# A change to a kernel

A Trainium2 kernel in raw Bass. Each change is traced through the code before it is run; then its result is given, and at the end why.

## The inputs

From the reference program:

~~~python
D_MODEL = 1024
BATCH = 1
SEQ = 256
DEPTH = 2
N_MIXERS = 2
N_META = 16
GDN_HEADS = 8
GDN_HEAD_DIM = 128
GDN_WIDTH = GDN_HEADS * GDN_HEAD_DIM
GDN_CONV = 4
CHUNK = 64
META_PAD = (-N_META) % CHUNK
SC_WIDTH = D_MODEL
SC_CONV = 3
D_FF = 2816
FFN_CONV = 3
N_LAYERS_A = (DEPTH + 1) // 2
N_LAYERS_B = DEPTH // 2
ALPHA = (2.0 * DEPTH) ** 0.25
BETA_INIT = (8.0 * DEPTH) ** -0.25
LN_EPS = 1e-5
RMS_EPS = 1e-6
L2_EPS = 1e-6
DEPTH_2 = 1
FOURIER_GROUPS = 4
FOURIER_WIDTH = D_MODEL // 2
FOURIER_GROUP_DIM = FOURIER_WIDTH // FOURIER_GROUPS
MLA_HEADS = 8
QK_NOPE_DIM = 64
QK_ROPE_DIM = 32
V_HEAD_DIM = (D_MODEL // 2) // MLA_HEADS
Q_LORA_RANK = 384
KV_LORA_RANK = 256
Q_BLOCK = 128
ROPE_THETA = 10000.0
NORM_EPS = 1e-6
N_ADA = 9
W_IN_COLS = FOURIER_WIDTH + Q_LORA_RANK + KV_LORA_RANK + QK_ROPE_DIM + 2 * D_MODEL
SPLIT_1 = FOURIER_WIDTH
SPLIT_2 = SPLIT_1 + Q_LORA_RANK
SPLIT_3 = SPLIT_2 + KV_LORA_RANK
SPLIT_4 = SPLIT_3 + QK_ROPE_DIM
_drawn_inputs = setup_inputs
def setup_inputs(seed=0):
    out = dict(first_inputs(seed))
    for name, value in second_inputs(seed + 1).items():
        if name != "x":
            out[name + "_2"] = value
    return out
def setup_inputs(seed=0):
    import zlib
    import numpy as np
    out = dict(_drawn_inputs(seed))
    spreads = {}
    factors = {'a_norm': 8.0,
     'ada_b_2': 4.644,
     'ffn1_norm_2': 8.0,
     'mix_norm_2': 8.0,
     'q_norm_2': 8.0,
     'w_q_up_2': 8.0,
     'kv_norm_2': 8.0,
     'w_kv_up_2': 4.573,
     'w_mla_out_2': 4.599,
     'ffn2_norm_2': 64.0,
     'final_norm_2': 8.847}
    for name, (base, spread) in spreads.items():
        noise = np.random.default_rng([zlib.crc32(name.encode()), seed]).standard_normal(out[name].shape)
        drawn = base * np.exp(spread * noise) if base else spread * noise
        out[name] = __import__('jax').numpy.asarray(drawn.astype(out[name].dtype))
    for name, factor in factors.items():
        out[name] = (out[name] * factor).astype(out[name].dtype)
    return out
~~~

## The kernel

This version passes the check below. Parts that the changes do not touch are left out, as marked.

~~~python
from contextlib import ExitStack
import numpy as np
import concourse.bass as bass
from concourse import mybir
F32 = mybir.dt.float32
F32R = mybir.dt.float32r
I32 = mybir.dt.int32
ALU = mybir.AluOpType
ACT = mybir.ActivationFunctionType
AX = mybir.AxisListType
P = 128
D = 1024
KT = D // P
SEQ = 256
META = 16
TOK = SEQ + META
D_FF = 2816
FT = D_FF // P
HEADS = 8
NBLK = 2 * HEADS + 1
MB = NBLK - 1
GROUPS = [(0, 4), (4, 4), (8, 4), (12, 4), (16, 1)]
ALPHA = (2.0 * 2) ** 0.25
LN_EPS, RMS_EPS, L2_EPS, NORM_EPS = 1e-5, 1e-6, 1e-6, 1e-6
SM_SCALE = 96 ** -0.5
PI_IN = float(np.nextafter(np.float32(np.pi), np.float32(0)))
TWO_PI = (6.28125, 0.0019350051879882812, 3.019916050e-7)
LEVELS = 7
N_A = 262
N_F0 = 260
N_B = 258
N_F1 = 256
SLOTS = 4
SLOT_BLOCKS = FT // 2
U_V, U_Z = 2 * KT, 3 * KT
U_FIRST, U_NEXT = (U_V, U_V + 1, U_V + 2), U_V + 3
class Phase:
    def __init__(self, name, first, units, blocks):
        self.name, self.first, self.units, self.blocks = name, first, units, blocks
def plan():
    first, out = 0, []
    for name, units, blocks in [
        ("a_in", 32, KT), ("a_out", 8, KT), ("up0", 2 * FT, KT), ("down0", 16, SLOT_BLOCKS),
        ("b_cx", 16, KT), ("b_gate", 8, KT), ("b_out", 8, KT), ("up1", 2 * FT, KT), ("down1", 16, SLOT_BLOCKS),
        ("up2", 2 * FT, KT), ("down2", 16, SLOT_BLOCKS), ("mix", 48, KT),
        ("up3", 2 * FT, KT), ("down3", 16, SLOT_BLOCKS),
    ]:
# ... lines 48 to 50 left out
PHASES = plan()
PH = {p.name: p for p in PHASES}
UNITS = PHASES[-1].first + PHASES[-1].units
BLOCKS_AFTER = {p.name: q.blocks for p, q in zip(PHASES, PHASES[1:])}
ADA_OPS = 9 * KT
ADA_AT = {"up0": 0, "down0": FT, "b_cx": FT + 16, "b_gate": FT + 24, "up1": FT + 28}
CONV_AT = {"up0": 0, "b_cx": FT, "up1": FT + KT}
GATE_AT = {"up0": 0, "up1": FT, "up2": 2 * FT, "up3": 3 * FT}
LATE_AT = {"up2": 0, "up3": FT}
Y_AT = {0: 0, 1: KT, 2: 2 * KT, 3: 3 * KT, 5: 4 * KT, 7: 5 * KT}
N_SH = SEQ + 2
HID_AT = {"up0": 0, "b_gate": FT, "up1": FT + KT, "up2": 2 * FT + KT, "up3": 3 * FT + KT}
SUMS_AT = {i: i * KT for i in range(8)}
X_LAT, X_UF, X_GA, X_Q, X_K, X_V, X_GB, X_GC, X_FO, X_MO, X_OUT = 1, 6, 10, 14, 17, 19, 20, 28, 32, 36, 40
RHS_AT = {"x": 0, "gdn": 8, "ln0": 16, "ln1": 24, "ln2": 32, "rms0": 40, "rms1": 48, "rms2": 56}
C_IDENT, C_MEAN, C_ONES, C_CAUSAL, C_CAUSAL_META, C_SAME_META, C_LEVEL = range(7)
C_PAIR = C_LEVEL
N_CONST = C_LEVEL + LEVELS
# ... lines 69 to 73 left out
V_ACONV = _place(24 * 4)
V_FCONV = _place(2 * FT * 3)
V_BCONV = _place(KT * 3)
V_LN = _place(8 * KT)
V_ANORM = _place(1)
V_ALOG = _place(NBLK)
V_DT = _place(NBLK)
V_HEAD = _place(HEADS)
V_C = _place(KT)
V_ADAB = _place(9 * KT)
V_NORM = _place(4 * KT)
V_QN = _place(3)
V_KVN = _place(2)
V_INVF = _place(1)
V_SIGN = _place(1)
N_VEC = _at
def build(nc, io):
    ctx = ExitStack()
    with ctx:
        sem = lambda name: ctx.enter_context(nc.semaphore(name))
# ... lines 94 to 104 left out
        hf = new("hf", [P, KT, TOK])
        xb_at = spot[0]
        xb = new("xb", [P, KT, TOK])
        hhi = new("hhi", [P, KT, TOK], F32R)
        hlo_at = spot[0]
        hlo = new("hlo", [P, KT, TOK], F32R)
        sqb = at("sqb", [P, KT, TOK], F32, hlo_at)
        arena = spot[0]
        ahi = new("ahi", [P, FT, N_F0], F32R)
        alo = new("alo", [P, FT, N_F0], F32R)
# ... lines 115 to 117 left out
        tb = new("tb", [P, 2, TOK])
        ab = new("ab", [P, 2, TOK])
        sb = new("sb", [P, 2, TOK])
        cm = new("cm", [P, N_CONST, P])
        vec = new("vec", [P, N_VEC])
        small = new("small", [P, 512])
# ... lines 124 to 171 left out
        ps = [ctx.enter_context(nc.psum_tensor(f"ps{i}", [P, 512], F32)) for i in range(8)]
# ... lines 173 to 175 left out
        unit_done = sem("unit_done")
        tiles_read = sem("tiles_read")
# ... lines 178 to 181 left out
        f_tap, f_conv, f_gate, hid_hi, hid_ready = sem("f_tap"), sem("f_conv"), sem("f_gate"), sem("hid_hi"), sem("hid_ready")
        mean_mm, xc_ready, sq_ready, var_mm, y_ready, hf_ready = (sem(n) for n in ("mean_mm", "xc_ready", "sq_ready", "var_mm", "y_ready", "hf_ready"))
        sum_ready, guess_ready, eps_ready = sem("sum_ready"), sem("guess_ready"), sem("eps_ready")
        dve_step, act_step = sem("dve_step"), sem("act_step")
        out_done = sem("out_done")
        sums = sb[:, 1, :]
        ident = cm[:, C_IDENT, :]
        ones = cm[:, C_ONES, :]
        def v1(i):
            return vec[:, i:i + 1] if isinstance(i, int) else vec[:, bass.ds(i, 1)]
# ... lines 192 to 207 left out
        def eps_of(eps):
            c = 316 + (eps == RMS_EPS)
            return small[:, c:c + 1]
        def ln_shift(i):
            return lambda m: col(V_LN + (2 * i + 1) * KT + m)
        def ln_gain(i):
            return lambda m: col(V_LN + 2 * i * KT + m)
# ... lines 215 to 225 left out
        def split_hi(act, t, s, blocks):
            if not blocks:
                return
            act.wait_ge(raw_loaded[s], t * 16 + 16)
            if not isinstance(t, int) or t:
                act.wait_ge(unit_done, t * SLOTS + (s + 1 - SLOTS))
            nc.scalar.activation(whi[:, s, 0:blocks * P], raw[:, s, 0:blocks * P], ACT.Copy).then_inc(hi_split, 1)
        def split_lo(dve, t, s, blocks):
            if not blocks:
                return
            dve.wait_ge(hi_split, t * SLOTS + (s + 1))
            nc.vector.tensor_tensor(wlo[:, s, 0:blocks * P], raw[:, s, 0:blocks * P],
                                    whi[:, s, 0:blocks * P], ALU.subtract).then_inc(lo_split, 1)
        def steps(eng, phase, body):
            t0, n = phase.first // SLOTS, phase.units // SLOTS
            after = BLOCKS_AFTER.get(phase.name, 0)
            whole = n if after == phase.blocks else n - 1
            with eng.Fori(0, whole) as i:
                body(i + t0, i, phase.blocks)
            if whole < n:
                body(n - 1 + t0, n - 1, after)
        def bcast(row, n):
            return row.unsqueeze(1).to_broadcast([P, n, row.shape[-1]])
# ... lines 249 to 255 left out
            def after(self, n=None):
                self.eng.wait_ge(self.s, self.n if n is None else n)
# ... lines 258 to 301 left out
        def _(act):
# ... lines 303 to 398 left out
            act.wait_ge(o_read, 5)
            nc.scalar.activation(ex[:], ot[:], ACT.Square).then_inc(sq_gdn, 1)
            a_z(U_Z + 6)
            a_z(U_Z + 7)
            for h in range(HEADS):
                act.wait_ge(og_ready, h + 1)
                nc.scalar.activation(hhi[:, h, 0:N_A], ogb[:, h, :], ACT.Copy).then_inc(rhs_hi, 1)
            def act_splits(phase):
                def body(t, i, blocks):
                    for s in range(SLOTS):
                        split_hi(act, t + 1, s, blocks)
                steps(act, phase, body)
            def act_hidden(name, n, taps=None):
                def body(t, i, blocks):
                    for p in range(2):
                        s0, s1 = 2 * p, 2 * p + 1
                        j = i * 2 + p
                        act.wait_ge(unit_done, t * SLOTS + (s0 + 1))
                        if taps is not None:
                            c = j + CONV_AT[name]
                            nc.scalar.activation(tb[:, p, 0:n], ps[s0][:, 0:n], ACT.Copy, scale=col(j * 3 + taps)).then_inc(f_tap, 1)
                            split_hi(act, t + 1, s0, blocks)
                            act.wait_ge(f_conv, c * 2 + 2)
                            nc.scalar.activation(sb[:, p, 0:n], tb[:, p, 0:n], ACT.Silu).then_inc(f_gate, 1)
                        else:
                            nc.scalar.activation(sb[:, p, 0:n], ps[s0][:, 0:n], ACT.Silu).then_inc(f_gate, 1)
                            split_hi(act, t + 1, s0, blocks)
                        split_hi(act, t + 1, s1, blocks)
                        act.wait_ge(tiles_read, t * SLOTS + (SLOTS + s0 + 2))
                        nc.scalar.activation(ahi[:, j, 0:n], ab[:, p, 0:n], ACT.Copy).then_inc(hid_hi, 1)
                steps(act, PH[name], body)
            def act_square(m, n, src):
                nc.scalar.activation(sqb[:, m, 0:n], src[:, m, 0:n], ACT.Square).then_inc(sq_ready, 1)
            def act_norm(i, n, eps, shift, version=None, src=None, ready=None):
                mine(nc.scalar.activation(small[:, 314:315], eps_of(eps), ACT.Abs_reciprocal_sqrt))
                if src is not None:
                    for m in range(KT):
                        ready(m)
                        act_square(m, n, src)
                act.wait_ge(var_mm, i + 1)
                nc.scalar.activation(ab[:, 0, 0:n], ps[5][:, 0:n], ACT.Abs_reciprocal_sqrt, bias=eps_of(eps)).then_inc(guess_ready, 1)
                if version:
                    for m in range(KT):
                        act.wait_ge(y_ready, Y_AT[i] + m + 1)
                        nc.scalar.activation(hhi[:, m, 0:n], xb[:, m, 0:n], ACT.Identity, bias=shift(m)).then_inc(rhs_hi, 1)
                if i < 4:
                    for m in range(KT):
                        act.wait_ge(y_ready, Y_AT[i] + m + 1)
                        nc.scalar.activation(hf[:, m, 0:n], xb[:, m, 0:n], ACT.Identity, bias=shift(m)).then_inc(hf_ready, 1)
            def act_ln(i, n, version=None):
                act_norm(i, n, LN_EPS, ln_shift(i), version, xb, lambda m: act.wait_ge(xc_ready, i * KT + m + 1))
            def act_late_norm(i, which, version, ready, squares, left):
                for m in range(KT):
                    ready(m)
                    if m == 0:
                        nc.scalar.activation(hhi[:, :, SEQ:N_SH], shifts(which), ACT.Copy)
                    nc.scalar.activation(hhi[:, m, 0:SEQ], hf[:, m, 0:SEQ], ACT.Copy, scale=a_of(which)(m)).then_inc(rhs_hi, 1)
                for m in left:
                    nc.scalar.activation(squares[:, m, 0:SEQ], hf[:, m, 0:SEQ], ACT.Square).then_inc(sq_ready, 1)
                mine(nc.scalar.activation(small[:, 314:315], eps_of(RMS_EPS), ACT.Abs_reciprocal_sqrt))
                act.wait_ge(var_mm, i + 1)
                nc.scalar.activation(ab[:, 0, 0:SEQ], ps[5][:, 0:SEQ], ACT.Abs_reciprocal_sqrt, bias=eps_of(RMS_EPS)).then_inc(guess_ready, 1)
            def act_hidden_late(name):
                def body(t, i, blocks):
                    for p in range(2):
                        s0, s1 = 2 * p, 2 * p + 1
                        j = i * 2 + p
                        split_hi(act, t + 1, s0, blocks)
                        act.wait_ge(late_g, j + (LATE_AT[name] + 1))
                        nc.scalar.activation(sb[:, p, 0:SEQ], tb[:, p, 0:SEQ], ACT.Silu, bias=small[:, 302 + p:303 + p]).then_inc(f_gate, 1)
                        split_hi(act, t + 1, s1, blocks)
                        act.wait_ge(tiles_read, t * SLOTS + (SLOTS + s0 + 2))
                        nc.scalar.activation(ahi[:, j, 0:SEQ], ab[:, p, 0:SEQ], ACT.Copy).then_inc(hid_hi, 1)
                steps(act, PH[name], body)
            def act_down_squares(name, i):
                def body(t, j, blocks):
                    for s in range(0, SLOTS, 2):
                        for k in range(2):
                            split_hi(act, t + 1, s + k, blocks)
                        m = j * 2 + s // 2
                        act.wait_ge(tiles_read, t * SLOTS + (SLOTS + s + 2))
                        nc.scalar.activation(sqb[:, m, 0:SEQ], hf[:, m, 0:SEQ], ACT.Square).then_inc(sq_ready, 1)
                steps(act, PH[name], body)
            act.wait_ge(eps_ready, 1)
            nc.scalar.activation(small[:, 300:308], vec[:, V_C:V_C + KT], ACT.Silu).then_inc(c_ready, 1)
            act_splits(PH["a_out"])
            act_ln(0, N_A, "ln0")
            act_hidden("up0", N_F0, V_FCONV)
            act_splits(PH["down0"])
            act_ln(1, N_F0, "ln1")
            def b_cx(t, i, blocks):
                for p in range(2):
                    act.wait_ge(unit_done, t * SLOTS + (2 * p + 1))
                    act.wait_ge(tiles_read, t * SLOTS + (2 * p + SLOTS))
                    nc.scalar.activation(tb[:, p, 0:N_F0], ps[2 * p][:, 0:N_F0], ACT.Copy).then_inc(f_tap, 1)
                    split_hi(act, t + 1, 2 * p, blocks)
                    split_hi(act, t + 1, 2 * p + 1, blocks)
            def b_gate(t, i, blocks):
                for s in range(SLOTS):
                    split_hi(act, t + 1, s, blocks)
                    act.wait_ge(tiles_read, t * SLOTS + (SLOTS + s + 1))
                    nc.scalar.activation(ahi[:, i * SLOTS + s, 0:N_B], ab[:, s % 2, 0:N_B], ACT.Copy).then_inc(hid_hi, 1)
            steps(act, PH["b_cx"], b_cx)
            steps(act, PH["b_gate"], b_gate)
            act_splits(PH["b_out"])
            act_ln(2, N_B, "ln2")
            act_hidden("up1", N_F1, V_FCONV + FT * 3)
            act_splits(PH["down1"])
            act_ln(3, N_F1)
            MIX = PH["mix"]
            M0 = MIX.first // SLOTS
# ... lines 510 to 620 left out
        def _(dve):
            mine = Steps(dve, dve_step)
            def step(instruction):
                mine(instruction)
                mine.after()
# ... lines 626 to 635 left out
            R = slice(64, 96)
# ... lines 637 to 819 left out
            for h in range(HEADS):
                rhs_rest("gdn", h, ogb[:, h, :], N_A)
            def dve_ada(o, r):
                dve.wait_ge(ld_ada[r], (o // 2) * 16 + 16)
                dve.wait_ge(ada_done, o + 1)
                a_ = acc[:, o // KT, :] if isinstance(o, int) else acc[:, bass.ds(o // KT, 1), :].rearrange("p a n -> p (a n)")
                nc.vector.scalar_tensor_tensor(a_, ring[:, r, :], small[:, bass.ds(o + 440, 1)], a_, ALU.mult, ALU.add).then_inc(ada_done, 1)
            def dve_residual(name, n, off):
                phase = PH[name]
                per = 2 if phase.blocks == SLOT_BLOCKS else 1
                def rest(t, i, s, blocks):
                    for j in range(per):
                        split_lo(dve, t + 1, s + j, blocks)
                def body(t, i, blocks, last=False):
                    for s in range(0, SLOTS, per):
                        m = i * (SLOTS // per) + s // per
                        dve.wait_ge(unit_done, t * SLOTS + (s + per))
                        nc.vector.scalar_tensor_tensor(xb[:, m, 0:n], hf[:, m, off:off + n], ALPHA, ps[s][:, 0:n],
                                                       ALU.mult, ALU.add).then_inc(tiles_read, per)
                        dve.wait_ge(tiles_read, t * SLOTS + (SLOTS + s + per))
                        nc.vector.tensor_tensor(sums[:, 0:n], sums[:, 0:n], xb[:, m, 0:n], ALU.add).then_inc(sum_ready, 1)
                        if not last or s < SLOTS - per:
                            rest(t, i, s, blocks)
                            if name in ADA_AT:
                                for j in range(2):
                                    dve_ada(i * 4 + (ADA_AT[name] + s + j), j)
                step(nc.vector.memset(sums[:, 0:n], 0.0))
                t0, k = phase.first // SLOTS, phase.units // SLOTS
                with dve.Fori(0, k - 1) as i:
                    body(i + t0, i, phase.blocks)
                body(k - 1 + t0, k - 1, BLOCKS_AFTER[name], last=True)
                return lambda: rest(k - 1 + t0, k - 1, SLOTS - per, BLOCKS_AFTER[name])
            def dve_hidden(name, n, taps=None):
                def body(t, i, blocks):
                    for p in range(2):
                        s0, s1 = 2 * p, 2 * p + 1
# ... lines 856 to 869 left out
                        if name in ADA_AT:
                            dve_ada(i * 2 + (ADA_AT[name] + p), p)
                        dve.wait_ge(hid_hi, j + (HID_AT[name] + 1))
                        nc.vector.tensor_tensor(alo[:, j, 0:n], ab[:, p, 0:n], ahi[:, j, 0:n], ALU.subtract).then_inc(hid_ready, 1)
                        split_lo(dve, t + 1, s1, blocks)
                steps(dve, PH[name], body)
            def dve_norm(i, n, src, eps, gain, shift, version=None, dst=None, meanwhile=None):
                if i < 4:
                    dve.wait_ge(mean_mm, i + 1)
                    for m in range(KT):
                        nc.vector.tensor_tensor(xb[:, m, 0:n], xb[:, m, 0:n], ps[4][:, 0:n], ALU.subtract).then_inc(xc_ready, 1)
                if meanwhile:
                    meanwhile()
                dve.wait_ge(guess_ready, i + 1)
                v_, y_, t_ = tb[:, 0, 0:n], ab[:, 0, 0:n], sb[:, 0, 0:n]
                step(nc.vector.tensor_tensor(t_, y_, y_, ALU.mult))
                step(nc.vector.scalar_tensor_tensor(v_, ps[5][:, 0:n], eps, t_, ALU.add, ALU.mult))
                step(nc.vector.scalar_tensor_tensor(y_, v_, 3.0, y_, ALU.subtract, ALU.mult))
                dst = xb if dst is None else dst
                for m in range(KT):
                    nc.vector.scalar_tensor_tensor(dst[:, m, 0:n], src[:, m, 0:n], gain(m), y_, ALU.mult, ALU.mult).then_inc(y_ready, 1)
                if version:
                    for m in range(KT):
                        dve.wait_ge(rhs_hi, RHS_AT[version] + m + 1)
                        nc.vector.scalar_tensor_tensor(hlo[:, m, 0:n], xb[:, m, 0:n], shift(m), hhi[:, m, 0:n],
                                                       ALU.add, ALU.subtract).then_inc(rhs_ready, 1)
            def dve_ln(i, n, version=None, meanwhile=None):
                dve_norm(i, n, xb, LN_EPS, ln_gain(i), ln_shift(i), version, meanwhile=meanwhile)
            for i in range(4):
                mine(nc.vector.tensor_scalar(vec[:, V_LN + 2 * i * KT:V_LN + (2 * i + 1) * KT], vec[:, V_LN + 2 * i * KT:V_LN + (2 * i + 1) * KT],
                                             -0.5, None, ALU.mult))
            mine(nc.vector.tensor_scalar(vec[:, V_NORM + 3 * KT:V_NORM + 4 * KT], vec[:, V_NORM + 3 * KT:V_NORM + 4 * KT], -0.5, None, ALU.mult))
            step(nc.vector.tensor_scalar(vec[:, V_QN:V_QN + 5], vec[:, V_QN:V_QN + 5], -0.5, None, ALU.mult))
            dve.wait_ge(c_ready, 1)
            step(nc.vector.tensor_copy(small[:, 440:512].rearrange("p (n k) -> p n k", k=KT), bcast(small[:, 300:308], 9)))
            rest_of_splits = dve_residual("a_out", N_A, TOK - N_A)
            dve_ln(0, N_A, "ln0", meanwhile=rest_of_splits)
            dve_hidden("up0", N_F0, V_FCONV)
            rest_of_splits = dve_residual("down0", N_F0, N_A - N_F0)
            dve_ln(1, N_F0, "ln1", meanwhile=rest_of_splits)
            for j in range(2):
                dve_ada(ADA_AT["b_cx"] - 2 + j, j)
# ... lines 912 to 929 left out
            def b_gate(t, i, blocks):
                for s in range(SLOTS):
# ... lines 932 to 935 left out
                    if s % 2:
                        dve_ada(i * 2 + (ADA_AT["b_gate"] + s // 2), s // 2)
                    dve.wait_ge(hid_hi, m + (HID_AT["b_gate"] + 1))
                    nc.vector.tensor_tensor(alo[:, m, 0:N_B], ab[:, s % 2, 0:N_B], ahi[:, m, 0:N_B], ALU.subtract).then_inc(hid_ready, 1)
            steps(dve, PH["b_cx"], b_cx)
            dve.wait_ge(tiles_read, SLOTS + PH["b_gate"].first)
            steps(dve, PH["b_gate"], b_gate)
            rest_of_splits = dve_residual("b_out", N_B, N_F0 - N_B)
            dve_ln(2, N_B, "ln2", meanwhile=rest_of_splits)
            dve_hidden("up1", N_F1, V_FCONV + FT * 3)
            rest_of_splits = dve_residual("down1", N_F1, N_B - N_F1)
            dve_ln(3, N_F1, meanwhile=rest_of_splits)
            MIX = PH["mix"]
            M0 = MIX.first // SLOTS
# ... lines 950 to 1120 left out
        def _(pe):
            def unit(t, s, blocks, n, rhi, rlo, out=None, first=True, last=True, k0=0, k_wait=None):
                pe.wait_ge(lo_split, t * SLOTS + (s + 1))
                if first:
                    pe.wait_ge(tiles_read, t * SLOTS + (s + 1))
                out = ps[s][:, 0:n] if out is None else out
                for k in range(blocks):
                    if k_wait is not None:
                        k_wait(k)
                    w = slice(k * P, (k + 1) * P)
                    nc.tensor.matmul(out, whi[:, s, w], rhi(k0 + k), start=first and k == 0, stop=False)
                    nc.tensor.matmul(out, whi[:, s, w], rlo(k0 + k), start=False, stop=False)
                    ins = nc.tensor.matmul(out, wlo[:, s, w], rhi(k0 + k), start=False, stop=last and k == blocks - 1)
                ins.then_inc(unit_done, 1)
            def first_step(t, n, version, norm=None):
                for s in range(2):
                    pe.wait_ge(lo_split, t * SLOTS + s + 1)
                    pe.wait_ge(tiles_read, t * SLOTS + s + 1)
                    for k in range(KT):
                        if s == 0:
                            pe.wait_ge(rhs_hi, RHS_AT[version] + k + 1)
                        w = slice(k * P, (k + 1) * P)
                        nc.tensor.matmul(ps[s][:, 0:n], whi[:, s, w], hhi[:, k, 0:n], start=k == 0, stop=False)
                        nc.tensor.matmul(ps[s][:, 0:n], wlo[:, s, w], hhi[:, k, 0:n], start=False, stop=False)
                for s in range(2):
                    for k in range(KT):
                        if s == 0:
                            pe.wait_ge(rhs_ready, RHS_AT[version] + k + 1)
                        ins = nc.tensor.matmul(ps[s][:, 0:n], whi[:, s, k * P:(k + 1) * P], hlo[:, k, 0:n], start=False, stop=k == KT - 1)
                    ins.then_inc(unit_done, 1)
                for s in range(2, SLOTS):
                    if s == {4: 3, 6: 2}.get(norm):
                        pe_norm(norm, SEQ)
                    unit(t, s, KT, n, lambda k: hhi[:, k, 0:n], lambda k: hlo[:, k, 0:n])
            def stream(phase, n, version=None, norm=None):
                t0 = phase.first // SLOTS
                if version:
                    first_step(t0, n, version, norm)
                with pe.Fori(t0 + (1 if version else 0), t0 + phase.units // SLOTS) as t:
                    for s in range(SLOTS):
                        unit(t, s, KT, n, lambda k: hhi[:, k, 0:n], lambda k: hlo[:, k, 0:n])
# ... lines 1162 to 1310 left out
            pe.wait_ge(cols_ready, 2)
            for g in (4, 0, 1, 2, 3):
                spread([1, 2, 3, 4, 0][g], *GROUPS[g], 12).then_inc(mm_gb, 1)
            def down(name, n):
                t0 = PH[name].first // SLOTS
                def wait_for(h0, upto):
                    def k_wait(k):
                        if h0 + k in upto:
                            pe.wait_ge(hid_ready, HID_AT[name.replace("down", "up")] + h0 + k + 1)
                    return k_wait
                with pe.Fori(t0, t0 + PH[name].units // SLOTS) as t:
                    for s in range(SLOTS):
                        h0 = SLOT_BLOCKS * (s % 2)
                        unit(t, s, SLOT_BLOCKS, n, lambda k: ahi[:, k, 0:n], lambda k: alo[:, k, 0:n], out=ps[s - s % 2][:, 0:n],
                             first=s % 2 == 0, last=s % 2 == 1, k0=h0,
                             k_wait=wait_for(h0, range(FT)) if s < 2 else None)
            def mods(*vectors):
                pe.wait_ge(ada_done, (vectors[-1] + 1) * KT + 1)
                for i in vectors:
                    for m in range(KT):
                        last = nc.tensor.matmul(ps[6][:, KT * i + m:KT * i + m + 1], acc[:, i, m * P:(m + 1) * P], ones[:, 0:1], start=True, stop=True)
                last.then_inc(mods_mm, 1)
            def pe_norm(i, n):
                if i < 4:
                    pe.wait_ge(sum_ready, SUMS_AT[i] + KT)
                    nc.tensor.matmul(ps[4][:, 0:n], cm[:, C_MEAN, :], sums[:, 0:n], start=True, stop=True).then_inc(mean_mm, 1)
                if i >= 4:
                    pe.wait_ge(sum_ready, SUMS_AT[i] + KT)
                    nc.tensor.matmul(ps[5][:, 0:n], cm[:, C_MEAN, :], sums[:, 0:n], start=True, stop=True).then_inc(var_mm, 1)
                    return
                for m in range(KT):
                    pe.wait_ge(sq_ready, i * KT + m + 1)
                    last = nc.tensor.matmul(ps[5][:, 0:n], cm[:, C_MEAN, :], sqb[:, m, 0:n], start=m == 0, stop=m == KT - 1)
                last.then_inc(var_mm, 1)
            stream(PH["a_out"], N_A, "gdn")
            pe_norm(0, N_A)
            stream(PH["up0"], N_A, "ln0")
            down("down0", N_F0)
            pe_norm(1, N_F0)
            mods(0, 1, 2)
            stream(PH["b_cx"], N_F0, "ln1")
            stream(PH["b_gate"], N_F0)
            t0 = PH["b_out"].first // SLOTS
            with pe.Fori(t0, t0 + 2) as t:
                for s in range(SLOTS):
                    unit(t, s, KT, N_B, lambda k: ahi[:, k, 0:N_B], lambda k: alo[:, k, 0:N_B],
                         k_wait=None if s else lambda k: pe.wait_ge(hid_ready, HID_AT["b_gate"] + k + 1))
            pe_norm(2, N_B)
            mods(3, 4, 5)
            stream(PH["up1"], N_B, "ln2")
            down("down1", N_F1)
            pe_norm(3, N_F1)
            mods(6, 7, 8)
            MIX = PH["mix"]
            M0 = MIX.first // SLOTS
# ... lines 1366 to 1369 left out
                def k_wait(k):
                    if version:
                        pe.wait_ge(rhs_ready, RHS_AT[version] + k + 1)
                    elif k % 2 == 0:
                        pe.wait_ge(y_lo, k // 2 + 1)
# ... lines 1375 to 1543 left out
    for at_, v_ in ((V_ALOG, a["a_log"][0]), (V_DT, a["a_dt_bias"][0])):
# ... lines 1545 to 1557 left out
def mixing_layout(a, f):
# ... lines 1559 to 1579 left out
    f["pos"] = np.tile(a["positions_2"].astype(np.int32), (32, 1))
# ... lines 1581 to 1588 left out
    f["vec"][64:96, V_INVF] = np.tile(inv.astype(np.float32), 2)
# ... lines 1590 to 1593 left out
def kernel(**inputs):
# ... lines 1595 to 1598 left out
    io = {n: nc.dram_tensor("in_" + n, v.shape, mybir.dt.from_np(v.dtype), kind="ExternalInput").ap() for n, v in arrays.items()}
    io["out"] = nc.dram_tensor("out", (P, KT, SEQ), F32, kind="ExternalOutput").ap()
# ... lines 1601 to 1605 left out
~~~

## The check

Each version is built for the chip and then run in the instruction-level simulator with its race detector on. The run must end, and the outputs must be finite and agree with the reference within bounds. A version can fail by a data race, a semaphore race, a deadlock, NaN or inf, wrong values, a read of memory that it has not written, or a refusal by the build. The simulator fills memory that was never written with NaN and refuses most reads of bytes that still belong to an earlier tile. The race detector takes semaphore waits and drains, with what follows from them, as order. Queue order serves between TensorE's matmuls and transposes, except in the row-tile case below; on another engine it does not order a compute instruction's write after an earlier compute instruction's read, whatever the distance. It also counts as data races, when nothing orders them, two engines on one PSUM bank and 32-partition quadrant, reads included; two matmuls from different row tiles of one tiling mode into one bank and quadrant; and two Pool instructions in which different Q7 cores both read or both write the same 16 partitions, the cores being counted from each operand's start partition. A wait on an engine's compute instruction covers its earlier compute instructions. Most reads of SBUF or PSUM bytes last written under another tensor's name are refused, padding included.

## Change 1, to the kernel above

~~~diff
--- before.py
+++ after.py
@@ -60,7 +60,10 @@
 Y_AT = {0: 0, 1: KT, 2: 2 * KT, 3: 3 * KT, 5: 4 * KT, 7: 5 * KT}
 N_SH = SEQ + 2
 HID_AT = {"up0": 0, "b_gate": FT, "up1": FT + KT, "up2": 2 * FT + KT, "up3": 3 * FT + KT}
-SUMS_AT = {i: i * KT for i in range(8)}
+SUMS_AT = {i: (KT - 1) * min(i, 4) + KT * max(i - 4, 0) for i in range(8)}
+LN_PHASES = ("a_out", "down0", "b_out", "down1")
+RAW_TILES = {"a_out": 3, "down0": 2, "b_out": 3, "down1": 2}
+SHIFT_TILES = 2
 X_LAT, X_UF, X_GA, X_Q, X_K, X_V, X_GB, X_GC, X_FO, X_MO, X_OUT = 1, 6, 10, 14, 17, 19, 20, 28, 32, 36, 40
 RHS_AT = {"x": 0, "gdn": 8, "ln0": 16, "ln1": 24, "ln2": 32, "rms0": 40, "rms1": 48, "rms2": 56}
 C_IDENT, C_MEAN, C_ONES, C_CAUSAL, C_CAUSAL_META, C_SAME_META, C_LEVEL = range(7)
@@ -185,6 +188,7 @@
         dve_step, act_step = sem("dve_step"), sem("act_step")
         out_done = sem("out_done")
         sums = sb[:, 1, :]
+        v_ready, sq_sum = sem("v_ready"), sem("sq_sum")
         ident = cm[:, C_IDENT, :]
         ones = cm[:, C_ONES, :]
         def v1(i):
@@ -403,11 +407,6 @@
             for h in range(HEADS):
                 act.wait_ge(og_ready, h + 1)
                 nc.scalar.activation(hhi[:, h, 0:N_A], ogb[:, h, :], ACT.Copy).then_inc(rhs_hi, 1)
-            def act_splits(phase):
-                def body(t, i, blocks):
-                    for s in range(SLOTS):
-                        split_hi(act, t + 1, s, blocks)
-                steps(act, phase, body)
             def act_hidden(name, n, taps=None):
                 def body(t, i, blocks):
                     for p in range(2):
@@ -427,16 +426,34 @@
                         act.wait_ge(tiles_read, t * SLOTS + (SLOTS + s0 + 2))
                         nc.scalar.activation(ahi[:, j, 0:n], ab[:, p, 0:n], ACT.Copy).then_inc(hid_hi, 1)
                 steps(act, PH[name], body)
-            def act_square(m, n, src):
-                nc.scalar.activation(sqb[:, m, 0:n], src[:, m, 0:n], ACT.Square).then_inc(sq_ready, 1)
-            def act_norm(i, n, eps, shift, version=None, src=None, ready=None):
-                mine(nc.scalar.activation(small[:, 314:315], eps_of(eps), ACT.Abs_reciprocal_sqrt))
-                if src is not None:
-                    for m in range(KT):
-                        ready(m)
-                        act_square(m, n, src)
-                act.wait_ge(var_mm, i + 1)
-                nc.scalar.activation(ab[:, 0, 0:n], ps[5][:, 0:n], ACT.Abs_reciprocal_sqrt, bias=eps_of(eps)).then_inc(guess_ready, 1)
+            def act_before_ln(i, name, n):
+                phase = PH[name]
+                per = 2 if phase.blocks == SLOT_BLOCKS else 1
+                t0, k, after = phase.first // SLOTS, phase.units // SLOTS, BLOCKS_AFTER[name]
+                mine(nc.scalar.activation(small[:, 314:315], eps_of(LN_EPS), ACT.Abs_reciprocal_sqrt))
+                def square(m):
+                    act.wait_ge(xc_ready, i * KT + m + 1)
+                    if m >= 2:
+                        act.wait_ge(sq_sum, i * (KT - 1) + max(2, m - 1))
+                    nc.scalar.activation(ab[:, m % 2, 0:n], xb[:, m, 0:n], ACT.Square).then_inc(sq_ready, 1)
+                done = 0
+                for u in range(phase.units):
+                    if u == phase.units - 1:
+                        square(KT - 1)
+                    split_hi(act, t0 + u // SLOTS + 1, u % SLOTS, phase.blocks if u // SLOTS < k - 1 else after)
+                    tiles = (u + 1) // per
+                    if u % per == per - 1 and tiles > RAW_TILES[name] and tiles < KT:
+                        while done < tiles:
+                            square(done)
+                            done += 1
+            def act_norm(i, n, eps, shift, version=None):
+                if i < 4:
+                    act.wait_ge(v_ready, i + 1)
+                    nc.scalar.activation(ab[:, 0, 0:n], tb[:, 0, 0:n], ACT.Abs_reciprocal_sqrt).then_inc(guess_ready, 1)
+                else:
+                    mine(nc.scalar.activation(small[:, 314:315], eps_of(eps), ACT.Abs_reciprocal_sqrt))
+                    act.wait_ge(var_mm, i + 1)
+                    nc.scalar.activation(ab[:, 0, 0:n], ps[5][:, 0:n], ACT.Abs_reciprocal_sqrt, bias=eps_of(eps)).then_inc(guess_ready, 1)
                 if version:
                     for m in range(KT):
                         act.wait_ge(y_ready, Y_AT[i] + m + 1)
@@ -446,7 +463,7 @@
                         act.wait_ge(y_ready, Y_AT[i] + m + 1)
                         nc.scalar.activation(hf[:, m, 0:n], xb[:, m, 0:n], ACT.Identity, bias=shift(m)).then_inc(hf_ready, 1)
             def act_ln(i, n, version=None):
-                act_norm(i, n, LN_EPS, ln_shift(i), version, xb, lambda m: act.wait_ge(xc_ready, i * KT + m + 1))
+                act_norm(i, n, LN_EPS, ln_shift(i), version)
             def act_late_norm(i, which, version, ready, squares, left):
                 for m in range(KT):
                     ready(m)
@@ -481,10 +498,10 @@
                 steps(act, PH[name], body)
             act.wait_ge(eps_ready, 1)
             nc.scalar.activation(small[:, 300:308], vec[:, V_C:V_C + KT], ACT.Silu).then_inc(c_ready, 1)
-            act_splits(PH["a_out"])
+            act_before_ln(0, "a_out", N_A)
             act_ln(0, N_A, "ln0")
             act_hidden("up0", N_F0, V_FCONV)
-            act_splits(PH["down0"])
+            act_before_ln(1, "down0", N_F0)
             act_ln(1, N_F0, "ln1")
             def b_cx(t, i, blocks):
                 for p in range(2):
@@ -500,10 +517,10 @@
                     nc.scalar.activation(ahi[:, i * SLOTS + s, 0:N_B], ab[:, s % 2, 0:N_B], ACT.Copy).then_inc(hid_hi, 1)
             steps(act, PH["b_cx"], b_cx)
             steps(act, PH["b_gate"], b_gate)
-            act_splits(PH["b_out"])
+            act_before_ln(2, "b_out", N_B)
             act_ln(2, N_B, "ln2")
             act_hidden("up1", N_F1, V_FCONV + FT * 3)
-            act_splits(PH["down1"])
+            act_before_ln(3, "down1", N_F1)
             act_ln(3, N_F1)
             MIX = PH["mix"]
             M0 = MIX.first // SLOTS
@@ -824,31 +841,67 @@
                 dve.wait_ge(ada_done, o + 1)
                 a_ = acc[:, o // KT, :] if isinstance(o, int) else acc[:, bass.ds(o // KT, 1), :].rearrange("p a n -> p (a n)")
                 nc.vector.scalar_tensor_tensor(a_, ring[:, r, :], small[:, bass.ds(o + 440, 1)], a_, ALU.mult, ALU.add).then_inc(ada_done, 1)
-            def dve_residual(name, n, off):
+            def dve_residual(norm, name, n, off):
                 phase = PH[name]
                 per = 2 if phase.blocks == SLOT_BLOCKS else 1
-                def rest(t, i, s, blocks):
-                    for j in range(per):
-                        split_lo(dve, t + 1, s + j, blocks)
-                def body(t, i, blocks, last=False):
-                    for s in range(0, SLOTS, per):
-                        m = i * (SLOTS // per) + s // per
-                        dve.wait_ge(unit_done, t * SLOTS + (s + per))
-                        nc.vector.scalar_tensor_tensor(xb[:, m, 0:n], hf[:, m, off:off + n], ALPHA, ps[s][:, 0:n],
-                                                       ALU.mult, ALU.add).then_inc(tiles_read, per)
-                        dve.wait_ge(tiles_read, t * SLOTS + (SLOTS + s + per))
-                        nc.vector.tensor_tensor(sums[:, 0:n], sums[:, 0:n], xb[:, m, 0:n], ALU.add).then_inc(sum_ready, 1)
-                        if not last or s < SLOTS - per:
-                            rest(t, i, s, blocks)
-                            if name in ADA_AT:
-                                for j in range(2):
-                                    dve_ada(i * 4 + (ADA_AT[name] + s + j), j)
-                step(nc.vector.memset(sums[:, 0:n], 0.0))
-                t0, k = phase.first // SLOTS, phase.units // SLOTS
-                with dve.Fori(0, k - 1) as i:
-                    body(i + t0, i, phase.blocks)
-                body(k - 1 + t0, k - 1, BLOCKS_AFTER[name], last=True)
-                return lambda: rest(k - 1 + t0, k - 1, SLOTS - per, BLOCKS_AFTER[name])
+                t0, k, after, raw_tiles = phase.first // SLOTS, phase.units // SLOTS, BLOCKS_AFTER[name], RAW_TILES[name]
+                shift, squares = tb[:, 0, 0:n], sb[:, 0, 0:n]
+                x_of = lambda m: xb[:, m, 0:n]
+                h_of = lambda m: hf[:, m, off:off + n]
+                def lo_of(u):
+                    split_lo(dve, t0 + u // SLOTS + 1, u % SLOTS, phase.blocks if u // SLOTS < k - 1 else after)
+                def sum_up(m):
+                    if m == 0:
+                        return
+                    dve.wait_ge(tiles_read, SLOTS + phase.first + (m + 1) * per)
+                    if m > 1:
+                        dve.wait_ge(sum_ready, SUMS_AT[norm] + m)
+                    nc.vector.tensor_tensor(sums[:, 0:n], x_of(0) if m == 1 else sums[:, 0:n], x_of(m), ALU.add).then_inc(sum_ready, 2 if m == 1 else 1)
+                def square_up(m):
+                    dve.wait_ge(sq_ready, norm * KT + m + 1)
+                    if m > 1:
+                        dve.wait_ge(sq_sum, norm * (KT - 1) + m)
+                    if m:
+                        nc.vector.tensor_tensor(squares, ab[:, 0, 0:n] if m == 1 else squares, ab[:, m % 2, 0:n], ALU.add).then_inc(sq_sum, 2 if m == 1 else 1)
+                def centre_residual(m):
+                    step(nc.vector.scalar_tensor_tensor(h_of(m), h_of(m), ALPHA, shift, ALU.mult, ALU.subtract))
+                squared = 0
+                for m in range(KT):
+                    u = (m + 1) * per - 1
+                    if m == KT - 1 and per == 2:
+                        lo_of(u - 1)
+                    dve.wait_ge(unit_done, phase.first + u + 1)
+                    bank = ps[(u - per + 1) % SLOTS][:, 0:n]
+                    if m < raw_tiles:
+                        nc.vector.scalar_tensor_tensor(x_of(m), h_of(m), ALPHA, bank, ALU.mult, ALU.add).then_inc(tiles_read, per)
+                        if m < SHIFT_TILES:
+                            sum_up(m)
+                    else:
+                        nc.vector.tensor_tensor(x_of(m), h_of(m), bank, ALU.add).then_inc(xc_ready, 1)
+                        if m == KT - 1:
+                            break
+                        nc.vector.memset(small[:, 310:311], 0.0).then_inc(tiles_read, per)
+                        sum_up(m)
+                        centre_residual(m + 1)
+                    for j in range(u - per + 1, u + 1):
+                        lo_of(j)
+                        if name in ADA_AT:
+                            dve_ada(ADA_AT[name] + j, j % 2)
+                    if m == raw_tiles - 1:
+                        dve.wait_ge(mean_mm, 2 * norm + 1)
+                        step(nc.vector.tensor_scalar(shift, ps[4][:, 0:n], KT / SHIFT_TILES, None, ALU.mult))
+                        if m >= SHIFT_TILES:
+                            sum_up(m)
+                        for j in range(raw_tiles):
+                            if j == raw_tiles - 1:
+                                dve.wait_ge(sum_ready, SUMS_AT[norm] + raw_tiles)
+                            nc.vector.tensor_tensor(x_of(j), x_of(j), shift, ALU.subtract).then_inc(xc_ready, 1)
+                        centre_residual(m + 1)
+                    while m >= raw_tiles and squared <= m:
+                        square_up(squared)
+                        squared += 1
+                nc.vector.memset(small[:, 310:311], 0.0).then_inc(tiles_read, per)
+                return lambda: lo_of(phase.units - 1)
             def dve_hidden(name, n, taps=None):
                 def body(t, i, blocks):
                     for p in range(2):
@@ -874,25 +927,39 @@
                         split_lo(dve, t + 1, s1, blocks)
                 steps(dve, PH[name], body)
             def dve_norm(i, n, src, eps, gain, shift, version=None, dst=None, meanwhile=None):
+                v_, y_, t_ = tb[:, 0, 0:n], ab[:, 0, 0:n], sb[:, 0, 0:n]
+                dst = xb if dst is None else dst
+                ahead = 3
+                def take_rest(m):
+                    mine(nc.vector.tensor_tensor(xb[:, m, 0:n], xb[:, m, 0:n], tb[:, 1, 0:n], ALU.subtract))
                 if i < 4:
-                    dve.wait_ge(mean_mm, i + 1)
-                    for m in range(KT):
-                        nc.vector.tensor_tensor(xb[:, m, 0:n], xb[:, m, 0:n], ps[4][:, 0:n], ALU.subtract).then_inc(xc_ready, 1)
-                if meanwhile:
-                    meanwhile()
+                    rest, rest2 = tb[:, 1, 0:n], sb[:, 1, 0:n]
+                    dve.wait_ge(mean_mm, 2 * i + 2)
+                    step(nc.vector.scalar_tensor_tensor(rest, v_, -RAW_TILES[LN_PHASES[i]] / KT, ps[4][:, 0:n], ALU.mult, ALU.add))
+                    step(nc.vector.tensor_tensor(rest2, rest, rest, ALU.mult))
+                    dve.wait_ge(var_mm, i + 1)
+                    nc.vector.scalar_tensor_tensor(v_, ps[5][:, 0:n], eps, rest2, ALU.add, ALU.subtract).then_inc(v_ready, 1)
+                    for m in range(ahead):
+                        take_rest(m)
                 dve.wait_ge(guess_ready, i + 1)
-                v_, y_, t_ = tb[:, 0, 0:n], ab[:, 0, 0:n], sb[:, 0, 0:n]
                 step(nc.vector.tensor_tensor(t_, y_, y_, ALU.mult))
-                step(nc.vector.scalar_tensor_tensor(v_, ps[5][:, 0:n], eps, t_, ALU.add, ALU.mult))
+                if i < 4:
+                    step(nc.vector.tensor_tensor(v_, v_, t_, ALU.mult))
+                else:
+                    step(nc.vector.scalar_tensor_tensor(v_, ps[5][:, 0:n], eps, t_, ALU.add, ALU.mult))
                 step(nc.vector.scalar_tensor_tensor(y_, v_, 3.0, y_, ALU.subtract, ALU.mult))
-                dst = xb if dst is None else dst
                 for m in range(KT):
+                    if i < 4 and m >= ahead:
+                        take_rest(m)
+                        mine.after()
                     nc.vector.scalar_tensor_tensor(dst[:, m, 0:n], src[:, m, 0:n], gain(m), y_, ALU.mult, ALU.mult).then_inc(y_ready, 1)
                 if version:
                     for m in range(KT):
                         dve.wait_ge(rhs_hi, RHS_AT[version] + m + 1)
                         nc.vector.scalar_tensor_tensor(hlo[:, m, 0:n], xb[:, m, 0:n], shift(m), hhi[:, m, 0:n],
                                                        ALU.add, ALU.subtract).then_inc(rhs_ready, 1)
+                if meanwhile:
+                    meanwhile()
             def dve_ln(i, n, version=None, meanwhile=None):
                 dve_norm(i, n, xb, LN_EPS, ln_gain(i), ln_shift(i), version, meanwhile=meanwhile)
             for i in range(4):
@@ -902,10 +969,10 @@
             step(nc.vector.tensor_scalar(vec[:, V_QN:V_QN + 5], vec[:, V_QN:V_QN + 5], -0.5, None, ALU.mult))
             dve.wait_ge(c_ready, 1)
             step(nc.vector.tensor_copy(small[:, 440:512].rearrange("p (n k) -> p n k", k=KT), bcast(small[:, 300:308], 9)))
-            rest_of_splits = dve_residual("a_out", N_A, TOK - N_A)
+            rest_of_splits = dve_residual(0, "a_out", N_A, TOK - N_A)
             dve_ln(0, N_A, "ln0", meanwhile=rest_of_splits)
             dve_hidden("up0", N_F0, V_FCONV)
-            rest_of_splits = dve_residual("down0", N_F0, N_A - N_F0)
+            rest_of_splits = dve_residual(1, "down0", N_F0, N_A - N_F0)
             dve_ln(1, N_F0, "ln1", meanwhile=rest_of_splits)
             for j in range(2):
                 dve_ada(ADA_AT["b_cx"] - 2 + j, j)
@@ -940,10 +1007,10 @@
             steps(dve, PH["b_cx"], b_cx)
             dve.wait_ge(tiles_read, SLOTS + PH["b_gate"].first)
             steps(dve, PH["b_gate"], b_gate)
-            rest_of_splits = dve_residual("b_out", N_B, N_F0 - N_B)
+            rest_of_splits = dve_residual(2, "b_out", N_B, N_F0 - N_B)
             dve_ln(2, N_B, "ln2", meanwhile=rest_of_splits)
             dve_hidden("up1", N_F1, V_FCONV + FT * 3)
-            rest_of_splits = dve_residual("down1", N_F1, N_B - N_F1)
+            rest_of_splits = dve_residual(3, "down1", N_F1, N_B - N_F1)
             dve_ln(3, N_F1, meanwhile=rest_of_splits)
             MIX = PH["mix"]
             M0 = MIX.first // SLOTS
@@ -1132,7 +1199,7 @@
                     nc.tensor.matmul(out, whi[:, s, w], rlo(k0 + k), start=False, stop=False)
                     ins = nc.tensor.matmul(out, wlo[:, s, w], rhi(k0 + k), start=False, stop=last and k == blocks - 1)
                 ins.then_inc(unit_done, 1)
-            def first_step(t, n, version, norm=None):
+            def first_step(t, n, version, norm=None, until=SLOTS):
                 for s in range(2):
                     pe.wait_ge(lo_split, t * SLOTS + s + 1)
                     pe.wait_ge(tiles_read, t * SLOTS + s + 1)
@@ -1148,7 +1215,7 @@
                             pe.wait_ge(rhs_ready, RHS_AT[version] + k + 1)
                         ins = nc.tensor.matmul(ps[s][:, 0:n], whi[:, s, k * P:(k + 1) * P], hlo[:, k, 0:n], start=False, stop=k == KT - 1)
                     ins.then_inc(unit_done, 1)
-                for s in range(2, SLOTS):
+                for s in range(2, until):
                     if s == {4: 3, 6: 2}.get(norm):
                         pe_norm(norm, SEQ)
                     unit(t, s, KT, n, lambda k: hhi[:, k, 0:n], lambda k: hlo[:, k, 0:n])
@@ -1311,19 +1378,31 @@
             pe.wait_ge(cols_ready, 2)
             for g in (4, 0, 1, 2, 3):
                 spread([1, 2, 3, 4, 0][g], *GROUPS[g], 12).then_inc(mm_gb, 1)
-            def down(name, n):
+            def down(name, n, norm=None):
                 t0 = PH[name].first // SLOTS
                 def wait_for(h0, upto):
                     def k_wait(k):
                         if h0 + k in upto:
                             pe.wait_ge(hid_ready, HID_AT[name.replace("down", "up")] + h0 + k + 1)
                     return k_wait
-                with pe.Fori(t0, t0 + PH[name].units // SLOTS) as t:
-                    for s in range(SLOTS):
-                        h0 = SLOT_BLOCKS * (s % 2)
-                        unit(t, s, SLOT_BLOCKS, n, lambda k: ahi[:, k, 0:n], lambda k: alo[:, k, 0:n], out=ps[s - s % 2][:, 0:n],
-                             first=s % 2 == 0, last=s % 2 == 1, k0=h0,
-                             k_wait=wait_for(h0, range(FT)) if s < 2 else None)
+                def half(t, s):
+                    h0 = SLOT_BLOCKS * (s % 2)
+                    unit(t, s, SLOT_BLOCKS, n, lambda k: ahi[:, k, 0:n], lambda k: alo[:, k, 0:n], out=ps[s - s % 2][:, 0:n],
+                         first=s % 2 == 0, last=s % 2 == 1, k0=h0,
+                         k_wait=wait_for(h0, range(FT)) if s < 2 else None)
+                if norm is None:
+                    with pe.Fori(t0, t0 + PH[name].units // SLOTS) as t:
+                        for s in range(SLOTS):
+                            half(t, s)
+                    return
+                for u in range(PH[name].units):
+                    half(t0 + u // SLOTS, u % SLOTS)
+                    if u == SLOTS:
+                        shift_mm(norm, n)
+                    if u == PH[name].units - 2:
+                        sums_mm(norm, n)
+                        squares_mm(norm, n)
+                last_tile_mm(norm, n)
             def mods(*vectors):
                 pe.wait_ge(ada_done, (vectors[-1] + 1) * KT + 1)
                 for i in vectors:
@@ -1331,35 +1410,54 @@
                         last = nc.tensor.matmul(ps[6][:, KT * i + m:KT * i + m + 1], acc[:, i, m * P:(m + 1) * P], ones[:, 0:1], start=True, stop=True)
                 last.then_inc(mods_mm, 1)
             def pe_norm(i, n):
-                if i < 4:
-                    pe.wait_ge(sum_ready, SUMS_AT[i] + KT)
-                    nc.tensor.matmul(ps[4][:, 0:n], cm[:, C_MEAN, :], sums[:, 0:n], start=True, stop=True).then_inc(mean_mm, 1)
-                if i >= 4:
-                    pe.wait_ge(sum_ready, SUMS_AT[i] + KT)
-                    nc.tensor.matmul(ps[5][:, 0:n], cm[:, C_MEAN, :], sums[:, 0:n], start=True, stop=True).then_inc(var_mm, 1)
-                    return
-                for m in range(KT):
-                    pe.wait_ge(sq_ready, i * KT + m + 1)
-                    last = nc.tensor.matmul(ps[5][:, 0:n], cm[:, C_MEAN, :], sqb[:, m, 0:n], start=m == 0, stop=m == KT - 1)
-                last.then_inc(var_mm, 1)
-            stream(PH["a_out"], N_A, "gdn")
-            pe_norm(0, N_A)
+                pe.wait_ge(sum_ready, SUMS_AT[i] + KT)
+                nc.tensor.matmul(ps[5][:, 0:n], cm[:, C_MEAN, :], sums[:, 0:n], start=True, stop=True).then_inc(var_mm, 1)
+            mean = cm[:, C_MEAN, :]
+            def shift_mm(i, n):
+                pe.wait_ge(sum_ready, SUMS_AT[i] + SHIFT_TILES)
+                nc.tensor.matmul(ps[4][:, 0:n], mean, sums[:, 0:n], start=True, stop=True).then_inc(mean_mm, 1)
+            def sums_mm(i, n):
+                pe.wait_ge(xc_ready, i * KT + 1)
+                pe.wait_ge(sum_ready, SUMS_AT[i] + KT - 1)
+                nc.tensor.matmul(ps[4][:, 0:n], mean, sums[:, 0:n], start=True, stop=False)
+            def squares_mm(i, n):
+                pe.wait_ge(sq_sum, (i + 1) * (KT - 1))
+                nc.tensor.matmul(ps[5][:, 0:n], mean, sb[:, 0, 0:n], start=True, stop=False)
+            def last_tile_mm(i, n):
+                pe.wait_ge(xc_ready, i * KT + KT)
+                nc.tensor.matmul(ps[4][:, 0:n], mean, xb[:, KT - 1, 0:n], start=False, stop=True).then_inc(mean_mm, 1)
+                pe.wait_ge(sq_ready, i * KT + KT)
+                nc.tensor.matmul(ps[5][:, 0:n], mean, ab[:, (KT - 1) % 2, 0:n], start=False, stop=True).then_inc(var_mm, 1)
+            t0 = PH["a_out"].first // SLOTS
+            first_step(t0, N_A, "gdn", until=SLOTS - 1)
+            shift_mm(0, N_A)
+            for u in range(SLOTS - 1, 2 * SLOTS):
+                unit(t0 + u // SLOTS, u % SLOTS, KT, N_A, lambda k: hhi[:, k, 0:N_A], lambda k: hlo[:, k, 0:N_A],
+                     k_wait=(lambda k: sums_mm(0, N_A) if k == KT - 1 else None) if u == 2 * SLOTS - 1 else None)
+            squares_mm(0, N_A)
+            last_tile_mm(0, N_A)
             stream(PH["up0"], N_A, "ln0")
-            down("down0", N_F0)
-            pe_norm(1, N_F0)
+            down("down0", N_F0, norm=1)
             mods(0, 1, 2)
             stream(PH["b_cx"], N_F0, "ln1")
             stream(PH["b_gate"], N_F0)
             t0 = PH["b_out"].first // SLOTS
-            with pe.Fori(t0, t0 + 2) as t:
-                for s in range(SLOTS):
-                    unit(t, s, KT, N_B, lambda k: ahi[:, k, 0:N_B], lambda k: alo[:, k, 0:N_B],
-                         k_wait=None if s else lambda k: pe.wait_ge(hid_ready, HID_AT["b_gate"] + k + 1))
-            pe_norm(2, N_B)
+            def b_out_k(u):
+                def k_wait(k):
+                    if u == 0:
+                        pe.wait_ge(hid_ready, HID_AT["b_gate"] + k + 1)
+                    if u == 2 * SLOTS - 1 and k == KT - 1:
+                        sums_mm(2, N_B)
+                return k_wait
+            for u in range(2 * SLOTS):
+                unit(t0 + u // SLOTS, u % SLOTS, KT, N_B, lambda k: ahi[:, k, 0:N_B], lambda k: alo[:, k, 0:N_B], k_wait=b_out_k(u))
+                if u == 2:
+                    shift_mm(2, N_B)
+            squares_mm(2, N_B)
+            last_tile_mm(2, N_B)
             mods(3, 4, 5)
             stream(PH["up1"], N_B, "ln2")
-            down("down1", N_F1)
-            pe_norm(3, N_F1)
+            down("down1", N_F1, norm=3)
             mods(6, 7, 8)
             MIX = PH["mix"]
             M0 = MIX.first // SLOTS
~~~

### Trace

1. Hunks in order.
- Constants: `SUMS_AT` changes to 7 per layer norm, then 8; `RAW_TILES` and `SHIFT_TILES` are new.
- Semaphores `v_ready` and `sq_sum` are new.
- ACT: `act_splits` and `act_square` go. `act_before_ln` squares into `ab[:, m % 2]` between splits. `act_norm` reads `tb[:, 0]` for i < 4.
- DVE `dve_residual`: unrolled; it keeps a shift in `tb[:, 0]`, squares in `sb[:, 0]` and sums in `sb[:, 1]`, writes `hf`, and memsets `small[:, 310]`.
- DVE `dve_norm`: `rest` in `tb[:, 1]`, `rest2` in `sb[:, 1]`, `take_rest`, and `meanwhile` moved to the end.
- PE: `first_step(until)`, unrolled `down`, and `shift_mm`, `sums_mm`, `squares_mm`, `last_tile_mm` on `ps[4]` and `ps[5]`.

2. Counts of `sum_ready`. `sum_up(0)` returns, `sum_up(1)` adds 2, and `sum_up(2..6)` add 1 each, giving 7. Tile 7 breaks before its sum. `SUMS_AT` = 0, 7, 14, 21, 28, 36..., which matches. `sum_up(m)` waits for SUMS_AT + m, the value left by `sum_up(m-1)`. Norms from 4 on start at 28 and take 8 each; their printed wait uses `SUMS_AT[i] + KT`. The late increments are left out.

3. Counts of the others.
- `xc_ready`: raw_tiles subtractions plus 8 - raw_tiles residuals, 8 per norm, in tile order.
- `sq_ready`: 8. `sq_sum`: 2 + 5 = 7, and PE waits `(i + 1) * (KT - 1)`.
- `mean_mm`: `shift_mm` and `last_tile_mm`, so waits 2i+1 and 2i+2.
- `var_mm`: one per norm.
- `tiles_read`: raw tiles add `per`, the rest through the memset, the last one after the loop, 8·per in all.

4. Does the arithmetic hold? `ps[4]` is first the 1/1024 mean of x0+x1; times 8/2 it is the mean over 256 rows. Raw tiles enter `sums` unshifted, because `sum_up` runs before the subtraction; later tiles enter shifted. The full mean is therefore mean(xc) + raw/8·shift, and `rest` is `-raw/8*v_ + ps[4]`, which is mean(xc). The variance is `ps[5] + eps - rest²`. `take_rest` then centres each tile, and the -0.5 gain with `(v·t - 3)·y` is the same Newton step. Tile raw..7 is ALPHA·h - shift + bank. The values agree.

5. Can `sums` be overwritten while `shift_mm` reads it? With raw 3, `sum_up(2)` is held until after `dve.wait_ge(mean_mm, 2 * norm + 1)`, since `m < SHIFT_TILES` fails at m = 2. With raw 2 that wait is at m = 1 and `sum_up(2)` comes at m = 2. The wait closes both.

6. `x_of(j)` subtraction against the sums that read it. Tiles 0 and 1 are read by `sum_up(1)`, whose `sum_ready` PE awaited before `mean_mm`. Tile 2 in the raw-3 case is read by `sum_up(2)`, and j = 2 waits `SUMS_AT + 3`. Reading x2 in `sum_up(2)` follows a wait on its own `tiles_read`. For later tiles `sum_up(m)` waits on the memset's increment; a wait on an engine's compute instruction covers its earlier compute instructions, so the residual add is complete, as is its PSUM read before PE reuses the bank.

7. The square ping-pong. ACT square(2) waits for `sq_sum` 2, which `square_up(1)` gives after reading both halves. Square(3) also needs 2; square(4) needs 3 (`square_up(2)`); square(7) needs 6 (`square_up(5)`, the last reader of `ab[:, 1]`). Does anything protect square(0) and square(1) from older readers of `ab`? DVE's own reads precede `xc_ready`. From norm 1 on, ACT's reads gave `hid_hi`, awaited by DVE before. PE's previous read gave `var_mm`, awaited by DVE in the previous norm. The chain through `xc_ready` orders all three. The new guess write to `ab[:, 0]` follows `v_ready`, later than `square_up(6)`.

8. Deadlock, per = 1 (a_out, b_out). DVE m = 2 waits `mean_mm`. PE in a_out runs s = 0, 1, 2, then `shift_mm` needing sum 2, made at m = 1; b_out does it at `u == 2`. ACT at u = 3 splits, squares 0 and 1, then waits `sq_sum` 2. DVE at m = 3 passes `lo_of(3)` on that split and reaches `square_up(0..3)`; it proceeds. PE in unit 7, k = 7, waits sum 7, made at m = 6 from unit 6 only. Unit 7's weights come from `lo_of(3)`. ACT square(7) precedes split 7, and DVE takes `lo_of(7)` only at the end.

9. Deadlock, per = 2 (down). DVE m = 1 waits `mean_mm`; PE issues `shift_mm` after unit 4. Unit 4 needs `lo_of(0)` and `tiles_read` first + 5, while m = 0 already gave 4 + first + 2. Middle: ACT at u = 5 squares 0..2, DVE m = 2 does `lo_of(4)`, `lo_of(5)`, then the squares. End: after unit 14 PE waits sums and squares through tile 6, which need units 12 and 13 only. Tile 7 then has `lo_of(14)` before waiting for unit 15, and ACT's split 14 needs only unit 14 done. Unit 15's weights came from `lo_of(11)`. No cycle.

10. Moving `meanwhile` last: slot 3's low split now follows the `rhs_ready` increments. `first_step` consumes all of `rhs_ready` in slots 0 and 1 before slot 3 needs it, and ACT's `rhs_hi` needs only `y_ready`. For mix the PE loop body is left out; DVE awaits only ACT's guess there, so no wait back appears.

11. PSUM. `sums_mm` starts `ps[4]` again after `xc_ready` i·8+1, which follows the shift's completed step. The open groups in `ps[4]`, `ps[5]` and the unit's bank are in different banks; the Trainium skill confines a start flag's clearing to its bank. DVE reads `ps[4]` and `ps[5]` only after `mean_mm` 2i+2 and `var_mm`. ACT no longer reads `ps[5]` here. Each DVE instruction has one PSUM input.

12. `dve_norm` reuse. `rest2` overwrites `sums` after `mean_mm`, so PE's read in `sums_mm` is complete. `t_` overwrites the squares after `var_mm`. `take_rest` writes `xb` after PE's and ACT's reads, both behind `var_mm`. The `take_rest` calls of tiles 0..2 are covered by the three following `step` waits; the rest have `mine.after()`. `v_` is rewritten after `guess_ready`, which follows ACT's read.

13. Other overwrites. `centre_residual` writes `hf`, awaited by `step` before the add; ACT rewrites it after `y_ready`. `tb` and `sb` had ACT and DVE users ordered by `f_gate` and `hid_hi` waits; the gate lines are left out. ADA at down0 runs j = 0..13, and the explicit pair afterwards makes 16. Column 310 of `small` has no other printed user; hidden users, and hidden callers of the removed helpers, cannot be judged. The memsets are separated by `tiles_read` waits.

14. Weighing: no fault in the printed lines. The riskiest access is ACT's squares into `ab`, closed by the `sq_sum` wait and, for the first two, by `xc_ready`. Next is `sums` under `shift_mm`, closed by the `mean_mm` wait. The forecast is a pass, with the left-out lines as the remaining doubt.

Verdict before the run: it passes the check (chance of passing: 80 in 100).

### Result

The version passed the check. It also gave the right result on a Trainium2 chip.

## Why change 1 passed

A near version failed with a data race:

~~~text
RaceCondition: Single-core race (core 0)
WRITE(sb_63) without proper synchronization with prior op READ(sb_63) which is PE instruction #1406, but this WRITE is only synchronized with PE instructions through #1405.
Prior Instruction I-7162 :  PE Matmult wait:S[sum_ready]>=2 out=[dt.float32@ps4_set:[[512, 128], [1, 262]]] in=[dt.float32@sb_63_set+272:[[544, 128], [1, 262]], dt.float32@cm_64_set+128:[[1664, 128], [1, 128]]] start_tensor_calc=True stop_tensor_calc=True tile_size=(128, 128) tile_position=(0, 0)  update:S[mean_mm]++1
[cut]
~~~

From that version to this one:

~~~diff
--- before.py
+++ after.py
@@ -875,13 +875,6 @@
                     if m < raw_tiles:
                         nc.vector.scalar_tensor_tensor(x_of(m), h_of(m), ALPHA, bank, ALU.mult, ALU.add).then_inc(tiles_read, per)
-                        sum_up(m)
-                        if m == raw_tiles - 1:
-                            dve.wait_ge(mean_mm, 2 * norm + 1)
-                            step(nc.vector.tensor_scalar(shift, ps[4][:, 0:n], KT / SHIFT_TILES, None, ALU.mult))
-                            for j in range(raw_tiles):
-                                if j == raw_tiles - 1:
-                                    dve.wait_ge(sum_ready, SUMS_AT[norm] + raw_tiles)
-                                nc.vector.tensor_tensor(x_of(j), x_of(j), shift, ALU.subtract).then_inc(xc_ready, 1)
-                            centre_residual(m + 1)
+                        if m < SHIFT_TILES:
+                            sum_up(m)
                     else:
                         nc.vector.tensor_tensor(x_of(m), h_of(m), bank, ALU.add).then_inc(xc_ready, 1)
@@ -895,11 +888,18 @@
                         if name in ADA_AT:
                             dve_ada(ADA_AT[name] + j, j % 2)
+                    if m == raw_tiles - 1:
+                        dve.wait_ge(mean_mm, 2 * norm + 1)
+                        step(nc.vector.tensor_scalar(shift, ps[4][:, 0:n], KT / SHIFT_TILES, None, ALU.mult))
+                        if m >= SHIFT_TILES:
+                            sum_up(m)
+                        for j in range(raw_tiles):
+                            if j == raw_tiles - 1:
+                                dve.wait_ge(sum_ready, SUMS_AT[norm] + raw_tiles)
+                            nc.vector.tensor_tensor(x_of(j), x_of(j), shift, ALU.subtract).then_inc(xc_ready, 1)
+                        centre_residual(m + 1)
                     while m >= raw_tiles and squared <= m:
                         square_up(squared)
                         squared += 1
                 nc.vector.memset(small[:, 310:311], 0.0).then_inc(tiles_read, per)
-                for j in range(per):
-                    if name in ADA_AT:
-                        dve_ada(ADA_AT[name] + phase.units - per + j, j)
                 return lambda: lo_of(phase.units - 1)
             def dve_hidden(name, n, taps=None):
~~~

The easiest place to break was `sums`, which `shift_mm` reads once `sum_ready` reaches 2. DVE later rewrites those bytes with tile 2. With `RAW_TILES` of 3 in "a_out" and "b_out", tile 2 is still raw. The guard `if m < SHIFT_TILES:` therefore holds its `sum_up` back, and `dve.wait_ge(mean_mm, 2 * norm + 1)` runs first.

The near version called `sum_up(m)` for every raw tile before that wait. Its message names the PE reader: `S[sum_ready]>=2`, 262 columns of `sb_63` at +272, output `ps4`, `S[mean_mm]++1`. That is `shift_mm(0, N_A)`. The message as printed does not name the writer; in the near version's lines the next write to those bytes is `sum_up(2)`, which runs before the `mean_mm` wait. DVE's `unit_done` wait for tile 2 covers PE only through the preceding unit, which fits "only synchronized with PE instructions through #1405".

The deciding rule comes from the message and the stated check: a write needs a semaphore wait that covers an earlier read on another engine. The two-raw-tile phases never reach `sum_up(2)` before the wait. For the squares, ACT's `sq_sum` wait keeps the two `ab` halves from being overwritten before DVE has added them. The near version on a chip: not run.

The trace in hindsight. The forecast was right. Step 5 decided it: it named `sums` under `shift_mm` and closed it with the `mean_mm` wait, the order the near version lacked.

Step 10 is false in one place: "DVE awaits only ACT's guess there". For norm 3, `dve_norm` also waits for `mean_mm` 8 and `var_mm` 4 before `guess_ready` 4. PE issues both in `last_tile_mm` before the mix, so there is still no cycle. Step 11 is too broad where it says that DVE reads `ps[4]` only after `mean_mm` 2i+2: the shift's `tensor_scalar` reads it after 2i+1. That read is safe, since `sums_mm` waits for an `xc_ready` that follows it, as the same step says.

Steps 10 and 13 left the mix loop body, the gate lines and hidden users of the helpers and of column 310 open. The pass settles them for the checker; the chip run gave the right result.

To carry over. When a matmul is moved to read a partial running sum, find the next accumulation into those bytes and check that a wait that covers the matmul precedes it, for each tile count the code uses.
